# A change to a kernel

A Trainium2 kernel in Tile. Each change is traced through the code before it is run; then its result is given, and at the end why.

## The inputs

From the reference program:

~~~python
D_MODEL = 2048
BATCH = 1
SEQ = 256
DEPTH = 1
N_META = 16
CHUNK = 64
MIX_WIDTH = D_MODEL
GLA_WIDTH = MIX_WIDTH // 2
POOL_WIDTH = MIX_WIDTH - GLA_WIDTH
GLA_HEADS = 4
GLA_DV = GLA_WIDTH // GLA_HEADS
GLA_DK = GLA_DV // 2
GLA_KW = GLA_HEADS * GLA_DK
GATE_RANK = 16
GATE_TAU = 16.0
POOL_WINDOWS = (2, 4, 8, 16)
POOL_GROUPS = len(POOL_WINDOWS)
POOL_GC = POOL_WIDTH // POOL_GROUPS
D_FF = 4 * D_MODEL
EPS = 1e-6
SPLIT_POINTS = (
    GLA_KW,
    2 * GLA_KW,
    2 * GLA_KW + GLA_WIDTH,
    2 * GLA_KW + 2 * GLA_WIDTH,
    2 * GLA_KW + 2 * GLA_WIDTH + GATE_RANK,
)
D_IN = 2 * GLA_KW + 2 * GLA_WIDTH + GATE_RANK + POOL_WIDTH
HEAD_DIM = 128
N_HEADS_DSA = 8
N_HEADS_MOBA = 8
KV_LATENT = 256
IDX_HEADS = 16
IDX_DIM = 64
DSA_TOPK_MAX = 256
MOBA_BLOCK = 256
MOBA_TOPK_MAX = 3
N_MEM = 256
N_HEADS_MEM = 4
D_FF_2 = -(-8 * D_MODEL // (3 * 256)) * 256
ATTN_Q_BLOCK = 128
MOBA_Q_BLOCK = 64
DSA_WIDTH = N_HEADS_DSA * HEAD_DIM
MEM_WIDTH = N_HEADS_MEM * HEAD_DIM
def setup_inputs(seed=0):
    out = dict(first_inputs(seed))
    for name, value in second_inputs(seed + 1).items():
        if name != "x":
            out[name + "_2"] = value
    return out
def setup_inputs(seed=0):
    import zlib
    import numpy as np
    out = dict(_drawn_inputs(seed))
    spreads = {}
    factors = {'norm1_w': 2.793,
     'gate_b': 3.238,
     'gla_norm_w': 6.375,
     'norm2_w': 3.283,
     'b_gate_2': 8.0,
     'kv_norm_g_2': 8.0,
     'idx_k_norm_g_2': 8.0,
     'idx_k_norm_b_2': 8.0}
    for name, (base, spread) in spreads.items():
        noise = np.random.default_rng([zlib.crc32(name.encode()), seed]).standard_normal(out[name].shape)
        drawn = base * np.exp(spread * noise) if base else spread * noise
        out[name] = __import__('jax').numpy.asarray(drawn.astype(out[name].dtype))
    for name, factor in factors.items():
        out[name] = (out[name] * factor).astype(out[name].dtype)
    return out
~~~

## The kernel

This version passes the check below. Parts that the changes do not touch are left out, as marked.

~~~python
from collections import deque
from contextlib import ExitStack
from types import GeneratorType
import numpy as np
import concourse.bass as bass
import concourse.tile as tile
from concourse import mybir
from concourse._compat import with_exitstack
F32 = mybir.dt.float32
F32R = mybir.dt.float32r
I32 = mybir.dt.int32
AF = mybir.ActivationFunctionType
OP = mybir.AluOpType
AX = mybir.AxisListType
SEQ = 256
D = 2048
# ... lines 17 to 26 left out
class Stream:
# ... lines 28 to 31 left out
    def fill(self):
        n = len(self.specs)
        nc = self.nc
        while True:
            moved = False
            if self.d < min(n, self.s + RAW):
                kq, cols, pieces = self.specs[self.d]
                t = self.pool.tile([128, kq, cols], F32, name="wraw", tag="wraw", bufs=RAW)
# ... lines 40 to 45 left out
            if self.s < min(n, self.i + min(LOOK, 1 + self.i // 5), self.d):
                kq, cols, _ = self.specs[self.s]
                t = self.raw.pop(self.s)
                hi = self.pool.tile([128, kq, cols], F32R, name="whi", tag="whi", bufs=SPLIT)
                lo = self.pool.tile([128, kq, cols], F32R, name="wlo", tag="wlo", bufs=SPLIT)
                nc.scalar.copy(hi, t)
# ... lines 52 to 68 left out
class Side:
# ... lines 70 to 73 left out
    def add(self, fn, deps=(), vec=False):
        t = Task(fn, tuple(deps))
        (self.vqueue if vec else self.queue).append(t)
        return t
    def post(self, gen):
        if isinstance(gen, GeneratorType) and next(gen, self) is not self:
            self.posts.append(gen)
    def step_posts(self):
        self.posts = [g for g in self.posts if next(g, self) is not self]
# ... lines 83 to 85 left out
    def pump(self, rush=False):
        if not rush:
            self.step_posts()
        for i in range(3):
            t = self.lanes[i]
            if t is None:
# ... lines 92 to 111 left out
def wtile(W, kbs, pieces):
    v = W.rearrange("(k p) n -> p k n", p=128)
    out, at = [], 0
    for c0, c1 in pieces:
        out.append((at, at + c1 - c0, v[:, kbs[0]:kbs[0] + len(kbs), c0:c1]))
# ... lines 117 to 122 left out
def hybrid_two_block_kernel(ctx: ExitStack, tc: tile.TileContext, a, out):
    nc = tc.nc
    ctx.enter_context(tc.manual_schedule())
    wp = ctx.enter_context(tc.tile_pool(name="wp", bufs=1))
    cp = ctx.enter_context(tc.tile_pool(name="cp", bufs=1))
    sp = ctx.enter_context(tc.tile_pool(name="sp", bufs=1))
    pp = ctx.enter_context(tc.tile_pool(name="pp", bufs=1, space=bass.MemoryType.PSUM))
    def big(tag, shape, dt=F32, name=None):
        return sp.tile(shape, dt, name=name or tag, tag=tag, bufs=1)
    def acc():
        return pp.tile([128, 512], F32, name="acc", tag="acc", bufs=6)
    def aux(lane):
        return pp.tile([128, 512], F32, name=f"aux{lane}", tag=f"aux{lane}", bufs=1)
    def tmp(lane, which, shape, dt=F32):
        return sp.tile(shape, dt, name=f"l{lane}{which}", tag=f"l{lane}{which}", bufs=1)
    def small(name, shape, bufs=2):
        return cp.tile(shape, F32, name=name, tag=name, bufs=bufs)
    side = Side()
    mm = nc.tensor.matmul
    V = nc.vector
    S = nc.scalar
# ... lines 144 to 148 left out
    ident = cp.tile([128, 128], F32, name="ident")
    res = big("res", [128, 2, D])
# ... lines 151 to 153 left out
    def early(d):
        if 1 <= d <= 7:
            load(hT[d // 4][:, d % 4], hTv[d], nc.sync)
        if d in (9, 11):
            t = (d - 9) // 2
            load(res[:, t], a["x"][128 * t:128 * t + 128], nc.sync)
        if d == 13:
            load(pw, a["pool_w"].rearrange("g (k p) n -> p g k n", p=128), nc.sync)
    load(ident, a["k_id"])
# ... lines 163 to 168 left out
    S.activation(one, one, AF.Copy, scale=one)
# ... lines 170 to 173 left out
    class TJob:
        def __init__(self, specs, kbs, blocks, rhs, evac, wide=False, before=None):
            self.specs, self.kbs, self.blocks = specs, kbs, blocks
            self.rhs, self.evac, self.wide, self.before = rhs, evac, wide, before
            prog.append(self)
        def run(self):
            banks = {}
            nt = len(self.kbs)
            for ti, kbs in enumerate(self.kbs):
# ... lines 183 to 185 left out
                for f, (c0, m) in enumerate(self.blocks):
                    if ti == 0:
                        banks[f] = acc()
                    b = banks[f]
                    for j, kb in enumerate(kbs):
# ... lines 191 to 193 left out
                        x = self.rhs(kb)
                        if self.wide:
                            n = x.shape[-1]
                            mm(b[:m, :n], wh, x[:, 0], start=first, stop=False)
                            mm(b[:m, :n], wh, x[:, 1], start=False, stop=False)
                            mm(b[:m, :n], wl, x[:, 0], start=False, stop=last)
                        else:
                            bv = b.rearrange("p (a n) -> p a n", a=2)
                            if first:
                                mm(bv, wh, x, start=True, stop=False, skip_group_check=True)
                                mm(bv[:, 1], wl, x[:, 0], start=False, stop=False, skip_group_check=True)
                            else:
                                mm(bv[:, 1], wl, x[:, 0], start=False, stop=False, skip_group_check=True)
                                mm(bv, wh, x, start=False, stop=last, skip_group_check=True)
# ... lines 208 to 210 left out
    class NJob:
        def __init__(self, specs, steps, widths, lhs, evac, before=None, tail=0):
            self.specs, self.steps, self.widths = specs, steps, widths
            self.lhs, self.evac, self.before, self.tail = lhs, evac, before, tail
            prog.append(self)
        def product(self, b, t, kb, j, hi, lo, n, first, last):
            x = self.lhs(kb)
            xh, xl = x[:, 0, t * 128:t * 128 + 128], x[:, 1, t * 128:t * 128 + 128]
            mm(b, xh, hi[:, j, :n], start=first, stop=False)
            mm(b, xh, lo[:, j, :n], start=False, stop=False)
            mm(b, xl, hi[:, j, :n], start=False, stop=last)
        def run(self):
# ... lines 223 to 225 left out
            nt = len(self.steps) - self.tail
            for ti, (g, kbs) in enumerate(self.steps[:nt]):
# ... lines 228 to 232 left out
                for t in range(2):
                    if g not in begun:
                        banks[g, t] = acc()
                    b = banks[g, t][:, :n]
                    for j, kb in enumerate(kbs):
                        first = g not in begun and j == 0
                        last = left[g] == 0 and j == len(kbs) - 1
                        self.product(b, t, kb, j, hi, lo, n, first, last)
# ... lines 241 to 245 left out
            tiles = [(kbs, *stream.next(fill=False)) for _, kbs in self.steps[nt:]]
            for t in range(2 if tiles else 0):
                g = self.steps[-1][0]
                n = self.widths[g]
                if g not in begun:
                    banks[g, t] = acc()
                for i, (kbs, hi, lo) in enumerate(tiles):
                    for j, kb in enumerate(kbs):
                        self.product(banks[g, t][:, :n], t, kb, j, hi, lo, n, g not in begun and i == j == 0,
# ... lines 255 to 257 left out
    class Call:
        specs = ()
        def __init__(self, fn, *args, flush=True):
# ... lines 261 to 265 left out
            prog.append(self)
# ... lines 267 to 272 left out
    def n_job(W, kbs, groups, lhs, evac, before=None, tail=0):
        steps = [(g, k) for g in range(len(groups)) for k in pairs(kbs)]
        NJob([wtile(W, k, [groups[g]]) for g, k in steps], steps,
             [c1 - c0 for c0, c1 in groups], lhs, evac, before, tail)
    def lo_half(b, scale=None):
        t = small("ev", [128, 256], bufs=4)
        if scale is None:
            S.copy(t, b[:, 256:512])
        else:
            S.activation(t, b[:, 256:512], AF.Copy, scale=scale)
        return t
    def join(dst, b, scale=None, rb=None):
        t = lo_half(b, scale)
        yield
        if dst is None:
            dst = t
        if scale is not None:
# ... lines 290 to 292 left out
        if rb is not None:
            V.tensor_tensor(dst, dst, rb, op=OP.mult)
        return dst
    def split(hi, lo, src):
        S.copy(hi, src)
        V.tensor_tensor(lo, src, hi.bitcast(F32), op=OP.subtract)
    def split_steps(hi, lo, src):
        yield
        S.copy(hi, src)
        yield
        V.tensor_tensor(lo, src, hi.bitcast(F32), op=OP.subtract)
    def power(dst, var, n, p=128):
        nc.gpsimd.tensor_tensor(dst[:p], var[:p], mhalf[:p, :n], op=OP.pow)
    def mean_square(mv, eps, p=128):
        v = small("rv", [128, 1], bufs=4)
        V.scalar_tensor_tensor(v[:p], mv[:p, 0:1], mv[:p, 0:1], mv[:p, 1:2], op0=OP.mult, op1=OP.add)
# ... lines 309 to 311 left out
    def square_scale(st, eps, name):
        def f(lane):
            rs = []
            for t in range(2):
                mv = small("mv", [128, 2], bufs=4)
                V.bn_aggr(mv, st[:, t])
                r = small("rq", [128, 1], bufs=2)
                V.reciprocal(r, mean_square(mv, eps))
                rs.append(r)
                yield 1
            rowb[name, "r"] = rs
        return f
    def row_scale(get, name, parts=((0, 128), (128, 128))):
        def f(lane):
            rb = cp.tile([128, L], F32, name="rb", tag="rb", bufs=1)
            rs = []
            for j, (c0, n) in enumerate(parts):
                r = small("rs", [128, 1], bufs=6)
                power(r, get(j, n), 1, n)
                rs.append(r)
# ... lines 332 to 334 left out
            at = sum(n for _, n in parts)
            for (c0, n), r in zip(parts, rs):
                nc.tensor.transpose(p[:, c0:c0 + n], r[:n].to_broadcast([n, 128]), ident[:n, :n])
            yield 1
            S.copy(rb[:, :at], p[:, :at])
            rowb[name], rowb[name, "r"] = rb, rs
            yield 1
        return f
    def turn_raw(XT, i, g):
        def f(lane):
            yield 4
            p = aux(lane).rearrange("p (k n) -> p k n", k=2)
            for k in range(2):
                for t in range(2):
                    nc.tensor.transpose(p[:, k, t * 128:t * 128 + 128],
                                        res[:, t, 256 * i + 128 * k:256 * i + 128 * k + 128], ident)
            yield 2
            for k in range(2):
                w = col(g + 2 * i + k)
                hi, lo = XT[:, 2 * i + k, 0], XT[:, 2 * i + k, 1]
                S.activation(hi, p[:, k], AF.Copy, scale=w)
# ... lines 356 to 358 left out
    class Turn:
        def __init__(self, XT, st, g, b):
# ... lines 361 to 363 left out
            self.mv = small("mw", [128, 2, 2], bufs=1)
            self.v, self.r, self.s = (small(f"l{i}", [128, 2], bufs=1) for i in "vrs")
        def scales(self, t0=0, t1=2):
            v, r, c = self.v[:, t0:t1], self.r[:, t0:t1], slice(t0, t1)
            for t in range(t0, t1):
                V.bn_aggr(self.mv[:, t], self.st[:, t])
            V.tensor_scalar(v, self.mv[:, c, 1], 1e-5, None, op0=OP.add)
            power(r, v, t1 - t0)
            if t0 == 0:
                V.scalar_tensor_tensor(self.s[:, c], self.mv[:, c, 0], -1.0, r, op0=OP.mult, op1=OP.mult)
        def prep(self, i, tiles=(0, 1)):
            c = slice(256 * i, 256 * i + 256)
            e = (S, V) if i < 2 else ((S, V)[i % 2], nc.gpsimd)
            for t in tiles:
                r = res[:, t, c]
                if e[t] is S:
                    S.activation(r, r, AF.Identity, scale=self.r[:, t:t + 1], bias=self.s[:, t:t + 1])
                else:
                    e[t].tensor_scalar(r, r, self.mv[:, t, 0:1], self.r[:, t:t + 1], op0=OP.subtract, op1=OP.mult)
        def pair(self, i, lane):
            p = aux(lane).rearrange("p (k n) -> p k n", k=2)
            for k in range(2):
                for t in range(2):
                    nc.tensor.transpose(p[:, k, t * 128:t * 128 + 128],
                                        res[:, t, 256 * i + 128 * k:256 * i + 128 * k + 128], ident)
            yield 2
            v = tmp(lane, "a", [128, 2, 256])
            j = slice(2 * i, 2 * i + 2)
            hi, lo = self.XT[:, j, 0], self.XT[:, j, 1]
            for k in range(2):
                g, b = col(self.g + 2 * i + k), col(self.b + 2 * i + k)
                if i % 2:
                    S.activation(hi[:, k], p[:, k], AF.Identity, scale=g, bias=b)
                    V.tensor_scalar(v[:, k], p[:, k], g, b, op0=OP.mult, op1=OP.add)
                else:
                    S.activation(v[:, k], p[:, k], AF.Identity, scale=g, bias=b)
            if i % 2 == 0:
                S.copy(hi, v)
# ... lines 402 to 422 left out
        def go_on(self):
# ... lines 424 to 426 left out
            for k in range(2):
                for t in range(2):
                    nc.tensor.transpose(p[k][:, t * 128:t * 128 + 128], res[:, t, 128 * k:128 * k + 128], ident)
            self.prep(1, (1,))
            v = [tmp(k, "a", [128, 256]) for k in range(2)]
            g, b = [col(self.g + k) for k in range(2)], [col(self.b + k) for k in range(2)]
            S.activation(v[0], p[0][:, :256], AF.Identity, scale=g[0], bias=b[0])
# ... lines 434 to 437 left out
        def upto(self, n):
            while self.at < min(n, KB // 2):
# ... lines 440 to 442 left out
                for _ in self.pair(self.at, self.at % 2):
# ... lines 444 to 446 left out
    def start():
        XA["x1"] = big("A", [128, KB, 2, L], F32R, name="x1t")
        XA["at"] = 0
        def f(lane):
# ... lines 451 to 453 left out
            for x, p in ((meta, 16), (res[:, 0], 128), (res[:, 1], 128)):
                v = small("rv", [128, 1], bufs=4)
                S.activation(junk[:p], x[:p], AF.Square, accum_out=v[:p])
                V.tensor_scalar(v[:p], v[:p], 1.0 / D, 1e-6, op0=OP.mult, op1=OP.add)
                vs.append(v)
# ... lines 459 to 462 left out
    def start_hook(ti):
        XT = XA["x1"]
        n = FIRST[min(ti + 1, len(FIRST) - 1)][-1] + 1
        while XA["at"] < n:
            i = XA["at"]
            src, w = hT[i // 8][:, i // 2 % 4, i % 2], col(C_N1 + i)
            S.activation(XT[:, i, 0], src, AF.Copy, scale=w)
# ... lines 470 to 476 left out
    def x1w(kb):
        return XA["x1"][:, kb]
    def x1(kb):
        return XA["x1"][:, kb, :, NMETA:L]
# ... lines 481 to 504 left out
    def pool_group(g):
        def f(lane):
# ... lines 507 to 524 left out
            for o in range(2):
                for c in range(2):
                    mm(p[:, o], pw[:, g, c, 128 * o:128 * o + 128], y[:, c], start=c == 0, stop=c == 1)
            for o in range(2):
                fb = 2 * g + o
                hi, lo = mix["pool"][:, fb, 0], mix["pool"][:, fb, 1]
                S.activation(hi, p[:, o], AF.Copy, scale=col(C_PS + fb))
# ... lines 532 to 536 left out
    def add_pools():
        for g in range(4):
            pools.append(side.add(pool_group(g)))
    t_job(W1, ALLK, 3088, x1w, lambda i, b: (S.copy if i % 2 else V.tensor_copy)(T1["pu"][:, i], b[:, :L]),
# ... lines 541 to 559 left out
    def gla_logg(lane):
# ... lines 561 to 564 left out
        for j, (c0, n) in enumerate(TT):
            p = aux(lane)
            mm(p[:n], gt["glr"][:, c0:c0 + n], gt["gw"], start=True, stop=True)
# ... lines 568 to 571 left out
        for fn, kw in ((AF.Exp, {"scale": -1.0}), (AF.Ln, {"bias": one})):
            for j, (c0, n) in enumerate(TT):
                S.activation(x[j][:n], x[j][:n], fn, **({"bias": one[:n]} if fn == AF.Ln else kw))
# ... lines 575 to 579 left out
    def gla_k(lane):
        for j, (c0, n) in enumerate(TT):
            p = aux(lane)
            mm(p[:n], gt["suf"][:n, :n], gt["lg"][j][:n], start=True, stop=True)
            yield 2
            e = tmp(lane, "a", [128, 512])
            S.activation(e[:n], p[:n], AF.Exp)
            yield 3
            p = aux(lane)
            for h in range(4):
                nc.tensor.transpose(p[:n, 128 * h:128 * h + 128], gt["kq"][:, h, c0:c0 + n], ident)
# ... lines 591 to 593 left out
    def gla_q(lane):
        gt["dec"] = small("dec", [128, 4, 3], bufs=1)
        kq = gt["kq"]
        for h in range(4):
            p = aux(lane)
            for j in range(2):
                mm(p[:, 128 * j:128 * j + 128], gt["lg"][j][:, 128 * h:128 * h + 128], gt["tri"], start=True, stop=True)
            yield 2
            e, ei = tmp(lane, "b", [128, 256]), tmp(lane, "c", [128, 256])
            S.activation(e, p[:, :256], AF.Exp)
            S.activation(ei, p[:, :256], AF.Exp, scale=-1.0)
# ... lines 605 to 609 left out
    def gla_v(lane):
        for j, (c0, n) in enumerate(TT):
            for g in range(2):
                p = aux(lane)
                for f in range(4):
                    nc.tensor.transpose(p[:n, 128 * f:128 * f + 128], T1["v"][:, 4 * g + f, c0:c0 + n], ident)
                yield 1
                dst = gt["v"][:n, j, 512 * g:512 * g + 512]
                (S.copy if g else V.tensor_copy)(dst, p[:n])
                yield 3
    def gla_head(h):
        def f(lane):
            ke, vn, kq, dec = gt["ke"], gt["v"], gt["kq"], gt["dec"]
            st = gt["st"][:, lane]
            hd, hv = slice(128 * h, 128 * h + 128), slice(256 * h, 256 * h + 256)
            p = aux(lane)
            mm(p[:, :256], ke[2][:16, hd], vn[:16, 2, hv], start=True, stop=True)
            yield 3
            S.copy(st[:, 0], p[:, :256])
            yield 3
            for c in range(3):
                p = aux(lane)
                r = slice(64 * (c % 2), 64 * (c % 2) + 64)
                mm(p[:, :256], ke[c // 2][r, hd], vn[r, c // 2, hv], start=True, stop=True)
# ... lines 634 to 638 left out
            for j in range(2):
                mm(p[:, 128 * j:128 * j + 128], kq[:, h, NMETA + 128 * j:NMETA + 128 * j + 128],
                   kq[:, h, L + 128 * j:L + 128 * j + 128], start=True, stop=True)
            yield 3
            sm = tmp(lane, "a", [128, 2, 128])
# ... lines 644 to 648 left out
            for j in range(2):
                for c in range(2):
                    at = L + 128 * j + 64 * c
                    mm(p[64 * c:64 * c + 64, j], kq[:, h, at:at + 64], st[:, 2 * j + c], start=True, stop=False,
                       skip_group_check=True)
                mm(p[:, j], sm[:, j], vn[:, j, hv], start=False, stop=True, skip_group_check=True)
            yield 3
            ss, rs = small("gss", [128, 2]), small("grs", [128, 2])
            junk = tmp(lane, "b", [128, 256])
            for j in range(2):
                S.activation(junk, p[:, j], AF.Square, accum_out=ss[:, j:j + 1])
            V.tensor_scalar(ss, ss, 1.0 / 256.0, 1e-6, op0=OP.mult, op1=OP.add)
            power(rs, ss, 2)
            yield 3
            for j in range(2):
                S.activation(gt["on"][:, h, j], p[:, j], AF.Copy, scale=rs[:, j:j + 1])
            yield 1
        return f
    def gla_out(h):
        def f(lane):
            p = aux(lane).rearrange("p (a n) -> p a n", a=2)
            for f in range(2):
                for j in range(2):
                    nc.tensor.transpose(p[:, f, 128 * j:128 * j + 128],
                                        gt["on"][:, h, j, 128 * f:128 * f + 128], ident)
            yield 1
            o = tmp(lane, "a", [128, 2, 256])
# ... lines 676 to 699 left out
    def after_r():
        mix["gla"] = big("m0", [128, 8, 2, SEQ], F32R, name="mixg")
        def sil(lane):
            for g in range(4):
                S.activation(T1["r"][:, 2 * g:2 * g + 2], T1["r"][:, 2 * g:2 * g + 2], AF.Silu)
# ... lines 705 to 720 left out
    def new_stats(name):
        stats[name] = small("st", [128, 2, 4, 6])
    XT = {}
    def xt(name):
        return lambda kb: XT[name][:, kb]
    def add_rows(name, turn=None, rows=None):
        def f(g, t, b):
            r = res[:, t, 512 * g:512 * g + 512]
            if rows:
                V.scalar_tensor_tensor(r, b, rowb[rows, "r"][t], r, op0=OP.mult, op1=OP.add)
# ... lines 731 to 739 left out
    def mixed(kb):
        return mix["gla"][:, kb] if kb < 8 else mix["pool"][:, kb - 8]
# ... lines 742 to 751 left out
    grp = [(512 * g, 512 * g + 512) for g in range(4)]
    NJob([wtile(a["w_out"], k, [grp[g]]) for g, k in steps], steps, [512] * 4, mixed,
# ... lines 754 to 759 left out
    def add_row_scale(name, st, square):
        def get(j, n):
            mv = small("mv", [128, 2], bufs=4)
            V.bn_aggr(mv, stats[st][:, j])
            return mean_square(mv, 1e-6)
# ... lines 765 to 782 left out
    def add_part(g, t, b):
        r = res[:, t, 512 * g:512 * g + 512]
        V.tensor_tensor(r, b, r, op=OP.add)
    def add_scaled(g, t, b):
        r = res[:, t, 512 * g:512 * g + 512]
        V.scalar_tensor_tensor(r, b, rowb["x2t", "r"][t], r, op0=OP.mult, op1=OP.add)
    def down(c, last):
        n_job(a["mlp_w2"], range(FCH * c, FCH * c + FCH), grp,
              lambda kb: hid[c][:, kb - FCH * c], add_rows("h2", ("x3t", C_NF), "x2t") if last else add_scaled)
# ... lines 792 to 808 left out
    def start2():
        wrow = row("g")
        def f(lane):
# ... lines 812 to 814 left out
            for t in range(2):
                for c in range(4):
                    r = res[:, t, 512 * c:512 * c + 512]
# ... lines 818 to 840 left out
    def latent_steps(t, b):
# ... lines 842 to 844 left out
        r2 = small("r2", [128, 1])
        V.tensor_tensor(r2, rx, rx, op=OP.mult)
        st = small("kst", [128, 2, 6])
        mv, mk = small("mv", [128, 2], bufs=4), small("mv", [128, 2], bufs=4)
# ... lines 849 to 851 left out
        V.bn_aggr(mv, st[:, 0])
        V.bn_aggr(mk, st[:, 1])
        v, r = small("v2", [128, 2]), small("w2", [128, 2])
        V.scalar_tensor_tensor(v[:, 0:1], mv[:, 0:1], mv[:, 0:1], mv[:, 1:2], op0=OP.mult, op1=OP.add)
# ... lines 856 to 858 left out
        power(r, v, 2)
        yield 1
        V.tensor_scalar(r, r, rx, None, op0=OP.mult)
# ... lines 862 to 872 left out
    NJob([wtile(W2, k, [(1024, 1280), (2304, 2384)]) for _, k in steps], steps, [336], x3, latent, raw_ready("x3t"))
    def latent_turn(lane):
        yield 4
        p = aux(lane).rearrange("p (k n) -> p k n", k=2)
        for k in range(2):
            for t in range(2):
                nc.tensor.transpose(p[:, k, 128 * t:128 * t + 128], b2["ckv"][:, t, 128 * k:128 * k + 128], ident)
# ... lines 880 to 884 left out
        for t in range(2):
            nc.tensor.transpose(p[:, 128 * t:128 * t + 128], b2["kx"][:, t].rearrange("p a n -> p (a n)"), ident)
# ... lines 887 to 902 left out
        side.add(load_uk, vec=True)
# ... lines 904 to 908 left out
    def index(t):
        def f(lane):
# ... lines 911 to 913 left out
            for hp in range(8):
                p = aux(lane).rearrange("p (a n) -> p a n", a=2)
                mm(p[:, :, :n], b2["qi"][:, hp, 128 * t:128 * t + 128], b2["kxT"][:, :, :n], start=True, stop=True)
                yield 3
                r = tmp(lane, "a", [128, 2, 256])
                S.activation(r[:, :, :n], p[:, :, :n], AF.Relu, scale=0.125)
# ... lines 920 to 927 left out
            neg = tmp(lane, "b", [128, 256])[:, :n]
# ... lines 929 to 931 left out
            cur = tmp(lane, "c", [128, 256])[:, :n]
            for i in range(8):
                m8 = small(f"m8_{lane}", [128, 8])
# ... lines 935 to 942 left out
    def softmax(lane, p, bias, slope, nk, pt=None, pace=2):
        at, spans = 0, []
        for n in nk:
            spans.append((at, at + n))
            at += n
        s = tmp(lane, "b", [128, 512])
        if bias is not None:
# ... lines 950 to 953 left out
        m, d = small(f"sm{lane}", [128, 2]), small(f"sd{lane}", [128, 2])
# ... lines 955 to 957 left out
        for t, (c0, c1) in enumerate(spans):
            S.activation(s[:, c0:c1], src[:, c0:c1], AF.Exp, bias=m[:, t:t + 1], accum_out=d[:, t:t + 1])
# ... lines 960 to 965 left out
        for i in range(at // 128):
            nc.tensor.transpose(q[:, 128 * i:128 * i + 128], s[:, 128 * i:128 * i + 128], ident)
        yield 1 * pace
        if pt is None:
            pt = tmp(lane, "c", [128, 384])
        S.copy(pt[:, :at], q[:, :at])
        yield 4 * pace
        return pt
    def causal_pv(p, v0, v1, pt):
        mm(p, v0, pt[:, 0:256], start=True, stop=False, skip_group_check=True)
        mm(p[:, 128:256], v1, pt[:, 256:384], start=False, stop=True, skip_group_check=True)
    def causal_head(lane, q, k, bias, h, v0, v1, out):
        p = aux(lane)
        for t, (c0, c1) in enumerate(RNG):
            mm(p[:, c0:c1], q[:, 128 * t:128 * t + 128], k[:, :c1 - c0], start=True, stop=True)
# ... lines 981 to 987 left out
    def dsa_head(h):
        def f(lane):
# ... lines 990 to 993 left out
            for k in range(2):
                mm(p[:, :256], uk[:, h, 0, 128 * k:128 * k + 128], ckvT[:, k], start=k == 0, stop=k == 1)
            for t in range(2):
                for k in range(2):
                    mm(p[:, 256 + 128 * t:384 + 128 * t], ckvT[:, k, 128 * t:128 * t + 128],
                       uk[:, h, 1, 128 * k:128 * k + 128], start=k == 0, stop=k == 1)
            yield 2
            kv = tmp(lane, "a", [128, 512])
            S.copy(kv, p)
# ... lines 1003 to 1006 left out
    def moba_head(h):
        c = slice(128 * h, 128 * h + 128)
# ... lines 1009 to 1028 left out
    def keep_v(g, t, b):
        r, dst = rowb["x3t", "r"][t], b2["vm"][:, t, 512 * g:512 * g + 512]
        if t:
            S.activation(dst, b, AF.Copy, scale=r)
        else:
            V.tensor_scalar(dst, b, r, None, op0=OP.mult)
    n_job(W2, ALLK, [(4432, 4944), (4944, 5456)], x3, keep_v)
# ... lines 1036 to 1046 left out
    def after_ga():
        side.finish(*tk["dsa"])
        b2["pa"] = [big("f1", [128, 8, SEQ], name="pa0"), big("pa", [128, 8, SEQ], name="pa8")]
        def f(lane):
            for i in range(KB):
                S.activation(b2["ga"][:, i], b2["ga"][:, i], AF.Sigmoid, bias=col(C_BG + i))
# ... lines 1053 to 1057 left out
    for g in range(4):
        t_job(a["w_o_dsa_2"], range(8), 512 * g, lambda kb: b2["oa"][:, kb], keep_a(g))
# ... lines 1060 to 1071 left out
    def mg(kb):
        m = b2["mg"]
        return m[0][:, kb] if kb < 8 else m[1][:, kb - 8] if kb < 12 else m[2][:, kb - 12]
# ... lines 1075 to 1086 left out
    for g in range(4):
# ... lines 1088 to 1092 left out
        def put_gb(i, b, g=g):
# ... lines 1094 to 1096 left out
            S.activation(d, d, AF.Sigmoid, bias=col(C_BG + 16 + 4 * g + i))
        t_job(W2, ALLK, 7504 + 512 * g, x3, put_gb)
        t_job(a["w_o_moba_2"], range(8), 512 * g, lambda kb: b2["ob"][:, kb], gate_b(g),
              before=ga_ready if g == 0 else None)
    def res_rows(name, then=None):
        def f(g, t, b):
            r = res[:, t, 512 * g:512 * g + 512]
# ... lines 1104 to 1108 left out
    def load_mem():
        b2["mem"] = [big(("e2", "pa")[t], [128, D], name="mem") for t in range(2)]
        b2["memT"] = [big("m1", [128, 8, 2, SEQ], F32R, name="memt0"), big("g", [128, 8, 2, SEQ], F32R, name="memt1")]
        def f(lane):
            yield 8
            for c in range(4):
                for t in range(2):
                    cs = slice(512 * c, 512 * c + 512)
                    load(b2["mem"][t][:, cs], a["mem_2"][128 * t:128 * t + 128, cs])
                    yield 4
            yield 8
            for i in range(8):
                p = aux(lane).rearrange("p (k n) -> p k n", k=2)
                for k in range(2):
                    for t in range(2):
                        c = 256 * i + 128 * k
                        nc.tensor.transpose(p[:, k, 128 * t:128 * t + 128], b2["mem"][t][:, c:c + 128], ident)
# ... lines 1126 to 1133 left out
    n_job(a["w_out_2"], ALLK, grp, mg, res_rows("y1"))
    def memx(kb):
        return b2["memT"][kb // 8][:, kb % 8]
    def set_mem():
        side.finish(tk["mem"])
        b2["qk"] = big("pa", [128, 8, SEQ], name="qk")
        b2["mv"] = big("pb", [128, 2, 512], name="mv")
# ... lines 1141 to 1148 left out
    def affine(i, tag_g, tag_b, pause, deps=()):
        g, b = row(tag_g), row(tag_b)
        def f(lane):
            for c in range(5):
# ... lines 1153 to 1159 left out
                for t in range(2):
                    cs = slice(512 * (c - 1), 512 * c)
                    V.tensor_tensor(res[:, t, cs], res[:, t, cs], g[:, cs], op=OP.mult)
                    V.tensor_tensor(res[:, t, cs], res[:, t, cs], b[:, cs], op=OP.add)
# ... lines 1164 to 1170 left out
    def mem_head(h):
        def f(lane):
            p = aux(lane)
            for t in range(2):
                mm(p[:, 256 * t:256 * t + 256], b2["qk"][:, h, 128 * t:128 * t + 128], b2["qk"][:, 4 + h],
# ... lines 1176 to 1180 left out
        b2["om"] = big("f1", [128, 4, 2, SEQ], F32R, name="om")
        b2["pt"] = big("e2", [128, 4, 512], name="pt")
        tk["mh"] = [side.add(mem_head(h)) for h in range(4)]
    Call(after_qmem)
    def keep_mv(g, t, b):
        (S.copy if t else V.tensor_copy)(b2["mv"][:, t], b)
    n_job(a["w_kv_mem_2"], ALLK, [(512, 1024)], memx, keep_mv)
    def mem_out():
        side.drain()
        ps = []
        for h in range(4):
            p = acc()
            ptv = b2["pt"][:, h].rearrange("p (t k n) -> p t k n", t=2, k=2)
            for k in range(2):
                mm(p[:, :256].rearrange("p (t n) -> p t n", t=2), b2["mv"][:, k, 128 * h:128 * h + 128], ptv[:, :, k],
                   start=k == 0, stop=k == 1)
            ps.append(p)
        for h in range(4):
            split(b2["om"][:, h, 0], b2["om"][:, h, 1], ps[h][:, :256])
    Call(mem_out)
    Name(new_stats, "y2")
    Name(lambda: ln_turn("x5t", "y2", C_G1, C_B1))
    n_job(a["w_o_mem_2"], range(4), grp, lambda kb: b2["om"][:, kb],
          res_rows("y2", [lambda: turn["x5t"].begin(), lambda: turn["x5t"].go_on()]), tail=2)
    FF = 5632
    chunks = [(0, 2), (2, 2), (4, 2), (6, 2), (8, 2), (10, 1)]
    fh = {}
    def set_fh(c, n):
        fh[c] = big(f"m{c % 2}", [128, 4 * n, 2, SEQ], F32R, name="fh")
    def set_sg(j):
        fh["sg", j] = big(f"e{2 + j % 2}", [128, 4, SEQ], name="sg")
    def gate_f(j):
        def f(i, b):
            d = fh["sg", j][:, i]
            yield from join(d, b)
            yield
            S.activation(d, d, AF.Silu)
        return f
    def up_f(c, j, at):
        def f(i, b):
            z = yield from join(None, b)
            V.tensor_tensor(z, z, fh["sg", j][:, i], op=OP.mult)
            yield from split_steps(fh[c][:, at + i, 0], fh[c][:, at + i, 1], z)
        return f
    def ffn_up(c):
        g0, n = chunks[c]
        Name(set_fh, c, n)
        for j in range(g0, g0 + n):
            Name(set_sg, j)
            t_job(a["w_ffn_in_2"], ALLK, 512 * j, xt("x5t"), gate_f(j), before=(lambda ti: turn["x5t"].upto(ti + 2)) if j == 0 else None)
            if j == 0:
                Name(affine, 1, "f0", "f1", 8)
            t_job(a["w_ffn_in_2"], ALLK, FF + 512 * j, xt("x5t"), up_f(c, j, 4 * (j - g0)))
    def first_rows(g, t, b):
        r = res[:, t, 512 * g:512 * g + 512]
        V.scalar_tensor_tensor(r, r, ALPHA, b, op0=OP.mult, op1=OP.add)
    def last_rows():
        g, b = a["ln_g_2"][2], a["ln_b_2"][2]
        fh["gr"] = row("e3")
        raw = big("f0", [64, D], name="gb")
        ro = fh["ro"] = big("f1", [64, D], F32R, name="ro")
        V.memset(raw, 0.0)
        for i, v in ((0, g), (1, g), (2, b), (32, g), (33, b)):
            load(raw[i:i + 1], v.rearrange("(r c) -> r c", r=1))
        fh["lt"], fh["rs"], fh["mv"] = [tmp(t, "a", [128, 64]) for t in range(2)], [], []
        for t in range(2):
            V.memset(fh["lt"][t], 0.0)
            V.memset(fh["lt"][t][:, 2:3], 1.0)
            V.memset(fh["lt"][t][:, 33:34], 1.0)
        def f(lane):
            for c in range(4):
                row_part(fh["gr"], g, c)
                yield 6
            S.copy(ro, raw)
            yield 4
            V.tensor_tensor(ro[32:64], raw[32:64], ro[32:64].bitcast(F32), op=OP.subtract)
            yield 1
        side.add(f, vec=True)
    def final_rows(g, t, b):
        cs = slice(512 * g, 512 * g + 512)
# ... lines 1261 to 1276 stand in the diff
        nh = cp.tile([128, 1], F32R, name="nh", tag="nh", bufs=2)
        V.scalar_tensor_tensor(n, fh["mv"][t][:, 0:1], -1.0, fh["rs"][t], op0=OP.mult, op1=OP.mult)
        V.tensor_copy(nh, n)
        V.tensor_copy(lt[:, 0:1], nh.bitcast(F32))
        V.tensor_copy(lt[:, 32:33], nh.bitcast(F32))
        V.tensor_tensor(lt[:, 1:2], n, nh.bitcast(F32), op=OP.subtract)
    def ffn_down(c):
        g0, n = chunks[c]
# ... lines 1285 to 1291 stand in the diff
        if c + 1 < len(chunks):
            ffn_up(c + 1)
        if c == len(chunks) - 2:
# ... lines 1295 to 1317 stand in the diff
        j.run()
_SHAPES = {
    "x": (256, 2048), "meta_tokens": (16, 2048), "w_in": (2048, 4112),
    "gate_w2": (16, 512), "gate_b": (512,), "pool_w": (4, 256, 256),
    "w_out": (2048, 2048), "mlp_w1": (2048, 8192),
    "mlp_w2": (8192, 2048), "final_norm_w": (2048,), "mem_2": (256, 2048), "w_in_2": (2048, 9552),
    "kv_norm_g_2": (256,), "idx_k_norm_g_2": (64,), "idx_k_norm_b_2": (64,),
    "w_o_dsa_2": (1024, 2048), "w_o_moba_2": (1024, 2048),
    "w_out_2": (2048, 2048), "w_q_mem_2": (2048, 512), "w_kv_mem_2": (2048, 1024), "w_o_mem_2": (512, 2048),
    "w_ffn_in_2": (2048, 11264), "w_ffn_out_2": (5632, 2048), "ln_g_2": (3, 2048), "ln_b_2": (3, 2048),
}
def _constants():
    i = np.arange(128)
    same = (i[:, None] // 64) == (i[None, :] // 64)
    upto = same & (i[:, None] <= i[None, :])
    sq = np.zeros((128, 512), np.float32)
    sq[:, 0:128] = upto
    sq[:, 256:384] = upto / 16.0
    sq[:, 384:512] = (same & (i[:, None] > i[None, :])) / 16.0
    dist = np.zeros((128, 384), np.float32)
    for c0, n, t0 in ((0, 128, 0), (128, 256, 128)):
        d = (i[:, None] + t0) - np.arange(n)[None, :]
        dist[:, c0:c0 + n] = np.where(d >= 0, d, BIG)
    return {"k_id": np.eye(128, dtype=np.float32), "k_sq": sq, "k_dist": dist}
def kernel(**inputs):
    import concourse.bacc as _bacc
    from concourse.bass_utils import run_bass_kernel_spmd as _run
    nc = _bacc.Bacc("TRN2", target_bir_lowering=False, num_devices=1)
    arrays, aps = {}, {}
    f = {k: np.asarray(v) for k, v in inputs.items()}
    h = np.concatenate([f["meta_tokens"], f["x"].reshape(SEQ, D)], axis=0)
    h = h.T.reshape(KB, 128, L).transpose(1, 0, 2).reshape(128, KB * L)
    ln_g, ln_b = f["ln_g_2"].reshape(3, D), f["ln_b_2"].reshape(3, D)
    v = [f["norm1_w"], f["norm2_w"], f["final_norm_w"], ln_g[0], ln_b[0], ln_g[1], ln_b[1], f["gla_norm_w"],
         f["pool_scale"], f["norm1_w"].reshape(-1)[:6 * 128], f["b_gate_2"]]
    cols = np.concatenate([i.reshape(-1) for i in v]).reshape(160, 128).T
    arrays["in_hT_dram"], arrays["in_cols_dram"] = np.ascontiguousarray(h), np.ascontiguousarray(cols)
    ukv = np.stack([f["w_uk_2"].reshape(8, 128, 256).transpose(0, 2, 1), f["w_uv_2"].reshape(8, 256, 128)], axis=1)
    ukv = ukv.reshape(8, 2, 2, 128, 128).transpose(3, 0, 1, 2, 4).reshape(128, 4096)
    arrays["in_ukv_dram"] = np.ascontiguousarray(ukv)
    for name, shape in _SHAPES.items():
        arrays[f"in_{name}_dram"] = np.ascontiguousarray(f[name].reshape(shape))
    for name, v in _constants().items():
        arrays[f"in_{name}_dram"] = v
    for key, v in arrays.items():
        aps[key[3:-5]] = nc.dram_tensor(key, v.shape, mybir.dt.from_np(v.dtype), kind="ExternalInput").ap()
    out = nc.dram_tensor("out_0_dram", (256, 2048), F32, kind="ExternalOutput").ap()
    with tile.TileContext(nc) as tc:
        hybrid_two_block_kernel(tc, aps, out)
    r = _run(nc, [arrays], core_ids=[0])
    return np.asarray(r.results[0]["out_0_dram"]).reshape(1, 256, 2048)
~~~

## The check

Each version is built for the chip and then run in the instruction-level simulator with its race detector on. The run must end, and the outputs must be finite and agree with the reference within bounds. A version can fail by a data race, a semaphore race, a deadlock, NaN or inf, wrong values, a read of memory that it has not written, or a refusal by the build. The simulator fills memory that was never written with NaN and refuses most reads of bytes that still belong to an earlier tile. Tile gives a tile its slot at its first write; tiles of one tag take their slots in the order in which the code first writes them, while other ready work may be reordered; a deadlock over slots is found when the kernel is built.

## Change 1, to the kernel above

~~~diff
--- before.py
+++ after.py
@@ -1261,16 +1261,21 @@
         r = res[:, t, cs]
         V.tensor_tensor(r, b, r, op=OP.add)
         V.bn_stats(stats["y3"][:, t, g], r)
-        if g < 3:
-            (V if g < 2 else nc.gpsimd).tensor_tensor(r, r, fh["gr"][:, cs], op=OP.mult)
+        if g < 2:
+            V.tensor_tensor(r, r, fh["gr"][:, cs], op=OP.mult)
             return
-        lt = fh["lt"][t]
-        mv, v, r = small("mv", [128, 2], bufs=4), small("rv", [128, 1], bufs=4), small("rs", [128, 1], bufs=6)
+        if g == 2:
+            nc.gpsimd.tensor_tensor(r, r, fh["gr"][:, cs], op=OP.mult)
+            return
+        mv, v, rs = small("mv", [128, 2], bufs=4), small("rv", [128, 1], bufs=4), small("rs", [128, 1], bufs=6)
         V.bn_aggr(mv, stats["y3"][:, t])
         V.tensor_scalar(v, mv[:, 1:2], 1e-5, None, op0=OP.add)
-        power(r, v, 1)
-        fh["rs"].append(r)
+        power(rs, v, 1)
+        nc.gpsimd.tensor_tensor(r, r, fh["gr"][:, cs], op=OP.mult)
+        fh["rs"].append(rs)
         fh["mv"].append(mv)
+        if t == 0:
+            shift_rows(0)
     def shift_rows(t):
         lt = fh["lt"][t]
         n = small("sh", [128, 1], bufs=2)
@@ -1285,7 +1290,8 @@
         ev = first_rows if c == 0 else final_rows if c == len(chunks) - 1 else add_part
         if c == 0:
             Name(lambda: side.finish(tk["affine"]))
-        n_job(a["w_ffn_out_2"], range(4 * g0, 4 * (g0 + n)), grp, lambda kb: fh[c][:, kb - 4 * g0], ev)
+        n_job(a["w_ffn_out_2"], range(4 * g0, 4 * (g0 + n)), grp, lambda kb: fh[c][:, kb - 4 * g0], ev,
+              tail=2 if ev is final_rows else 0)
     Name(new_stats, "y3")
     ffn_up(0)
     for c in range(len(chunks)):
@@ -1295,23 +1301,28 @@
             Name(last_rows)
         ffn_down(c)
     def finish():
-        gr, ro = fh["gr"], fh["ro"]
-        lt, rs = fh["lt"], fh["rs"]
-        for t in range(2):
-            shift_rows(t)
-        for t in range(2):
+        ro, lt, rs = fh["ro"], fh["lt"], fh["rs"]
+        def shift(t):
             p = aux(t)
-            nc.tensor.transpose(p[:64, :128], lt[t], ident)
-            lr = tmp(t, "b", [64, 128], F32R)
-            S.copy(lr, p[:64, :128])
+            nc.tensor.transpose(p[:, :128], lt[t], ident)
+            lr = tmp(t, "b", [128, 128], F32R)
+            S.copy(lr, p[:, :128])
+            qs = [acc() for _ in range(4)]
             for g in range(4):
-                cs = slice(512 * g, 512 * g + 512)
-                q = acc()
-                mm(q, lr, ro[:, cs], start=True, stop=True)
-                if g == 3:
-                    V.tensor_tensor(res[:, t, cs], res[:, t, cs], gr[:, cs], op=OP.mult)
-                V.scalar_tensor_tensor(res[:, t, cs], res[:, t, cs], rs[t], q, op0=OP.mult, op1=OP.add)
-                (nc.sync if g % 2 else nc.scalar).dma_start(out[128 * t:128 * t + 128, cs], res[:, t, cs])
+                mm(qs[g], lr, ro[:, 512 * g:512 * g + 512], start=True, stop=True)
+            return qs
+        def rows(t, g, q):
+            r = res[:, t, 512 * g:512 * g + 512]
+            V.scalar_tensor_tensor(r, r, rs[t], q, op0=OP.mult, op1=OP.add)
+            (nc.sync if g % 2 else nc.scalar).dma_start(out[128 * t:128 * t + 128, 512 * g:512 * g + 512], r)
+        q0 = shift(0)
+        rows(0, 0, q0[0])
+        shift_rows(1)
+        for g in (1, 2, 3):
+            rows(0, g, q0[g])
+        q1 = shift(1)
+        for g in range(4):
+            rows(1, g, q1[g])
     Call(finish)
     stream = Stream(nc, wp, [s for j in prog for s in j.specs], early)
     for j in prog:
~~~

### Trace

1. The hunks in order.
 - `final_rows`: the g == 2 multiply by `fh["gr"]` stays on GpSimd under its own branch. The `[128, 1]` tile becomes `rs` (tag "rs", bufs 6) and the name `lt` goes. The g == 3 multiply moves here from `finish`, onto GpSimd, and `shift_rows(0)` is called when t == 0.
 - `ffn_down`: the last chunk's `n_job` gets `tail=2`.
 - `finish`: a new `shift(t)` uses PSUM tags "aux0"/"aux1", a `tmp(t, "b")` tile grown from [64, 128] to [128, 128], and four `acc` tiles at once. The transpose output and the copy grow from 64 to 128 partitions. `rows` does the combination and the DMA.

2. Name `r` in `final_rows`. Before, `r` was rebound to the small tile. Now `r` stays the `res` slice, and the reciprocal root goes to `rs` through `power(rs, v, 1)`. `fh["rs"].append(rs)` keeps the tile that `rows` reads as `rs[t]`. Inside `finish`, `rs` is the list `fh["rs"]`, so `rs[0]` and `rs[1]` are [128, 1] scalars. No name is lost.

3. Does the multiply on GpSimd touch PSUM? Its operands are `res[:, t, cs]` and `fh["gr"][:, cs]`, both from SBUF pools. The PSUM operand `b` is read only by the Vector add. `V.bn_stats` reads r before the multiply rewrites it, and the layer above draws that dependency from tile accesses. Legal and ordered.

4. Is `shift_rows(0)` early enough and not too early? It reads `fh["mv"][0]`, `fh["rs"][0]` and `fh["lt"][0]`. The first two are appended on the lines just above the call, and `lt` comes from `last_rows`, queued at `c == len(chunks) - 2`. The function is defined after `final_rows` in the same scope and called only when jobs run, so the closure resolves. For t == 1 the call sits in `finish`, after `rows(0, 0, q0[0])`. It reads entries [1], which exist provided that `final_rows(3, 1, b)` has run before `Call(finish)`; `finish` already needed that.

5. `tail=2` on the last chunk. That chunk is (10, 1): kb 40 to 43. If `pairs` groups them by two as its name says (its body is left out), there are two steps per group and 8 steps in all, so the tail is steps 6 and 7, both of g = 3. In the tail loop `g not in begun` holds for g = 3 and `acc()` is taken per t. `first` is `g not in begun and i == j == 0`, so the start flag falls on the first product of each t. The end of that call and the evacuation are in left-out lines. The same form already serves `w_o_mem_2` with range(4) and `tail=2`, which has identical step counts. Each t has its own bank, so no zero region is shared. The printed lines give no fault here.

6. PSUM slots in `finish`. `acc` has 6 slots. `shift(0)` takes 4 and `shift(1)` another 4. The first two can take free slots once the final group's banks are released, and the third needs one release from q0. The readers of q0 are `rows(0, 0..3)`, all written before `shift(1)`, and none of them waits on q1. The chain moves forward, with no cycle. Six acc banks and two aux banks make 8, as before.

7. Space for `tmp(t, "b", [128, 128], F32R)`: 512 bytes per partition, under a tag that already serves [128, 512] F32, 2048 bytes. A tag is sized to its largest tile, so nothing grows.

8. Now the transpose: `nc.tensor.transpose(p[:, :128], lt[t], ident)`. What shape is `lt[t]`? The only line that makes it is in `last_rows`: `fh["lt"], ... = [tmp(t, "a", [128, 64]) for t in range(2)]`. No hunk touches that line. The Trainium skill's page "TensorE: Matmul & The Clock Gate" gives a transpose as `out = in.T @ identity`. With in [128, 64], `in.T` is [64, 128], and against the 128×128 identity the result is [64, 128]. The line before the change wrote exactly `p[:64, :128]`. The new output names 128 partitions and 128 columns. The input has 64 columns to supply them, so partitions 64 to 127 of the output have no source. Every other transpose printed keeps the pairing: `p[:n, 128 * h:...]` from n columns, `p[:, c0:c0 + n]` from n partitions with `ident[:n, :n]`.

9. Could `lt` be widened elsewhere? `shift_rows` writes columns 0, 1 and 32 of `lt`; `last_rows` clears the whole tile and sets columns 2 and 33. All are below 64. There is no rebinding of `fh["lt"]` in any hunk, and `finish` reads `fh["lt"]` directly. The width stays 64.

10. The matmul: `mm(qs[g], lr, ro[:, 512 * g:512 * g + 512], start=True, stop=True)`. `lr` is now [128, 128], so its contraction side is 128 partitions. `ro` is `big("f1", [64, D], F32R, name="ro")`, and `ro[:, ...]` has 64 partitions. The product is `lhsT.T @ rhs`: [128, 128] by [64, 512] does not contract. The old `lr` had 64 partitions and matched. This is a second mismatch, on an unconditional line, first met at t = 0, g = 0.

11. What would follow if neither call checked shapes? The transpose would leave partitions 64 to 127 of `p` unwritten by this tile, and `S.copy(lr, p[:, :128])` would read them: a read of unwritten or foreign bytes. That needs both the transpose and later the matmul to be accepted. Operands whose shapes cannot describe one instruction are ordinarily refused when the instruction is constructed, and that comes before any simulated cycle. How the builder words its check is not stated in the Trainium skill.

12. Remaining place: the DMAs in `rows` write disjoint row and column blocks of `out`, each after its own Vector write of `r`. The g == 3 multiply formerly in `finish` is now done once in `final_rows` and not repeated. Sound.

13. Weighing. Steps 2 to 7 and 12 close. Steps 8 and 10 show a transpose output of 128 partitions from a 64-column tile, and a matmul contracting 128 against 64, on every schedule. The forecast is a refusal at build, at the transpose in `shift(0)`. Failing that check, the matmul is the next place for one, and an unwritten PSUM read is the fallback.

Verdict before the run: the build refuses it (chance of passing: 4 in 100).

### Result

The version was refused by the build.

~~~text
AssertionError: matmul output partition dimension mismatch: expected 64 (lhsT free dimension), but got 128
  line 1329, in hybrid_two_block_kernel: j.run()
  line 264, in run: fn(*args)
  line 1318, in finish: q0 = shift(0)
  line 1307, in shift: nc.tensor.transpose(p[:, :128], lt[t], ident)
~~~

## Trying a fix

Step 8 found this: the message's 64 is the free width of `lt[t]`, its 128 the partitions of `p[:, :128]`. Returning output, copy and `lr` to 64 partitions also cures step 10's mismatch with `ro`; widening `lt` and `ro` would only add unused rows.

~~~diff
--- before.py
+++ after.py
@@ -1305,7 +1305,7 @@
         def shift(t):
             p = aux(t)
-            nc.tensor.transpose(p[:, :128], lt[t], ident)
-            lr = tmp(t, "b", [128, 128], F32R)
-            S.copy(lr, p[:, :128])
+            nc.tensor.transpose(p[:64, :128], lt[t], ident)
+            lr = tmp(t, "b", [64, 128], F32R)
+            S.copy(lr, p[:64, :128])
             qs = [acc() for _ in range(4)]
             for g in range(4):
~~~

The transpose output then has the 64 partitions that `lt[t]` supplies, the copy reads only those, and `lr` contracts over the 64 partitions of `ro`. The patch adds no tile or bank. The refusal came before the rest of `finish` was built, so the four-bank `acc` sequence is still unproven, though its readers precede each reuse. The new tail rests partly on left-out lines, but the same form already serves `w_o_mem_2`. Passing is likely. Chance of passing: 92 in 100.

The patched version passed the check.

The run confirms that 64 partitions in the transpose, the copy and `lr` satisfy the check; the patched version was not run on a chip. The patch cures the fault for the check and adds no order. It gives up only the widening to 128. Widening `lt` and `ro` is the other place to mend, and it was not tried. The three lines were tested together, so none is proven alone.

## Why change 1 failed

The Trainium skill's page "TensorE: Matmul & The Clock Gate" gives a transpose as `out = in.T @ identity`: the input's free columns become the output's partitions, and they must be equal in number. A matmul likewise needs the same partitions in both operands. Before the change the output slice, the copy and `lr` all kept the width of `lt` and the partitions of `ro`.

On a chip. The build refuses this version, so no program exists and nothing reaches a chip.

The trace in hindsight. The forecast was right. Step 8 decided it and holds; step 9, which also holds, ruled out a widening elsewhere. The message settles step 11's expectation that mismatched shapes are refused as the instruction is constructed. Step 10's mismatch in the `mm` on `lr` was not reached in the failing version, and the patched version does not have it. Step 5 rested on the left-out body of `pairs` and the left-out end of the tail loop. The patched version keeps `tail=2`, the four `acc` tiles and the early `shift_rows(0)`, so the check accepts them together.

To carry over. When a change resizes the input or the output of a transpose, find the free size of the input operand, from its slice or, where the whole tile is passed, from the line that creates the tile. Compare it with the output's partition count. Then compare the partitions of the copied result with those of the operand it is multiplied against.
